# A change to a kernel

A Trainium2 kernel in raw Bass. Each change is traced through the code before it is run; then its result is given, and at the end why.

## The inputs

From the reference program:

~~~python
D_MODEL = 1024
BATCH = 1
SEQ = 256
DEPTH = 2
DEC_BATCH = 8
DEC_SEQ = 8
PAST_LEN = 2048
PAGE_SIZE = 128
D_MIX = 2 * D_MODEL
HG_WIDTH = D_MIX // 2
HG_KDIM = 128
HG_HEADS = HG_WIDTH // HG_KDIM
HG_VDIM = HG_WIDTH // HG_HEADS
HG_CHUNK = 32
LB_FLOOR = 1e-30
M_DINNER = D_MIX - HG_WIDTH
M_HEADDIM = 64
M_HEADS = M_DINNER // M_HEADDIM
M_DSTATE = 128
M_GROUPS = 2
CONV_W = 4
CONV_DIM = M_DINNER + 2 * M_GROUPS * M_DSTATE
M_CHUNK = 64
DT_MIN = 0.001
DT_MAX = 0.1
D_FF = 2816
EPS = 1e-6
PROJ_SIZES = (HG_HEADS * HG_KDIM, HG_HEADS * HG_KDIM, HG_HEADS * HG_VDIM, HG_HEADS * HG_VDIM, M_DINNER, CONV_DIM, M_HEADS)
D_PROJ = sum(PROJ_SIZES)
PROJ_SPLITS = tuple(int(s) for s in np.cumsum(PROJ_SIZES)[:-1])
kernel_name = "hymba_hgrn2_mamba2_macaron_step"
_drawn_inputs = setup_inputs
def setup_inputs(seed: int = 0) -> dict:
    key = jax.random.key(seed)
    ks = jax.random.split(key, 24)
    f32 = jnp.float32
    def nrm(k, shape, fan):
        return jax.random.normal(k, shape, f32) * (fan ** -0.5)
    def gauss(k, shape, s=1.0):
        return jax.random.normal(k, shape, f32) * s
    dt = jnp.exp(jax.random.uniform(ks[9], (DEPTH, M_HEADS), f32) * (math.log(DT_MAX) - math.log(DT_MIN)) + math.log(DT_MIN))
    return {
        "x_prompt": gauss(ks[0], (BATCH, SEQ, D_MODEL)),
        "x_sample": gauss(ks[1], (DEC_BATCH, DEC_SEQ, D_MODEL)),
        "state_hgrn": gauss(ks[2], (DEPTH, DEC_BATCH, HG_HEADS, HG_KDIM, HG_VDIM), 0.5),
        "state_ssm": gauss(ks[3], (DEPTH, DEC_BATCH, M_HEADS, M_HEADDIM, M_DSTATE), 0.5),
        "state_conv": gauss(ks[4], (DEPTH, DEC_BATCH, CONV_W - 1, CONV_DIM)),
        "w_in": nrm(ks[5], (DEPTH, D_MODEL, D_PROJ), D_MODEL),
        "hg_lb_logits": gauss(ks[6], (DEPTH, HG_HEADS * HG_KDIM)),
        "conv_w": nrm(ks[7], (DEPTH, CONV_W, CONV_DIM), CONV_W),
        "conv_b": gauss(ks[8], (DEPTH, CONV_DIM), 0.02),
        "dt_bias": dt + jnp.log(-jnp.expm1(-dt)),
        "a_log": jnp.log(jax.random.uniform(ks[10], (DEPTH, M_HEADS), f32, minval=1.0, maxval=16.0)),
        "d_skip": 1.0 + gauss(ks[11], (DEPTH, M_HEADS), 0.1),
        "hg_norm_w": 1.0 + gauss(ks[12], (DEPTH, HG_WIDTH), 0.05),
        "ssm_norm_w": 1.0 + gauss(ks[13], (DEPTH, M_DINNER), 0.05),
        "w_out": nrm(ks[14], (DEPTH, D_MIX, D_MODEL), D_MIX),
        "ffn1_w_gate": nrm(ks[15], (DEPTH, D_MODEL, D_FF), D_MODEL),
        "ffn1_w_up": nrm(ks[16], (DEPTH, D_MODEL, D_FF), D_MODEL),
        "ffn1_w_down": nrm(ks[17], (DEPTH, D_FF, D_MODEL), D_FF),
        "ffn2_w_gate": nrm(ks[18], (DEPTH, D_MODEL, D_FF), D_MODEL),
        "ffn2_w_up": nrm(ks[19], (DEPTH, D_MODEL, D_FF), D_MODEL),
        "ffn2_w_down": nrm(ks[20], (DEPTH, D_FF, D_MODEL), D_FF),
        "norm_gain": 1.0 + gauss(ks[21], (DEPTH, 6, D_MODEL), 0.05),
    }
def setup_inputs(seed=0):
    import zlib
    import numpy as np
    out = dict(_drawn_inputs(seed))
    spreads = {}
    factors = {}
    for name, (base, spread) in spreads.items():
        noise = np.random.default_rng([zlib.crc32(name.encode()), seed]).standard_normal(out[name].shape)
        drawn = base * np.exp(spread * noise) if base else spread * noise
        out[name] = __import__('jax').numpy.asarray(drawn.astype(out[name].dtype))
    for name, factor in factors.items():
        out[name] = (out[name] * factor).astype(out[name].dtype)
    return out
~~~

## The kernel

This version passes the check below. Parts that the changes do not touch are left out, as marked.

~~~python
from contextlib import ExitStack
import concourse.bass as bass
from concourse import mybir
F32 = mybir.dt.float32
F32R = mybir.dt.float32r
I32 = mybir.dt.int32
U8 = mybir.dt.uint8
ACT = mybir.ActivationFunctionType
ALU = mybir.AluOpType
ds = bass.ds
P = 128
LAYERS = 2
# ... lines 13 to 17 left out
T = SEQ + NS
# ... lines 19 to 23 left out
MH, HD = 16, 64
# ... lines 25 to 61 left out
ROWS = ((slice(0, 128), slice(0, 2)), (slice(0, 64), slice(2, 3)))
class Signal:
    def __init__(self, ctx, nc, name, per_layer, before=0):
        self.sem = ctx.enter_context(nc.semaphore(name))
        self.per_layer, self.before = per_layer, before
    def after(self, l, n):
        return l * self.per_layer + (n + self.before)
# ... lines 69 to 71 left out
def build(nc, a, o, ctx):
    base = (nc.sbuf_base + 31) // 32 * 32
    top = nc.sbuf_usable_end
    def place(name, shape, dtype, at):
        size = 4 if dtype in (F32, F32R, I32) else 1
        n = size
        for s in shape[1:]:
            n *= s
        assert at + n <= top, (name, at + n, top)
        return nc.alloc_sbuf_tensor_at(name, shape, dtype, offset=at), (at + n + 31) // 32 * 32
    at = base
    X, at = place("X", [P, DT_, T], F32, at)
    at_xh = at
    XH, at = place("XH", [P, DT_, T], F32R, at)
    at_xl = at
    XL, at = place("XL", [P, DT_, T], F32R, at)
    at_hh = at
    HH, at = place("HH", [P, FT, T], F32R, at)
    at_hl = at
    HL, at = place("HL", [P, FT, T], F32R, at)
    RAW, at = place("RAW", [P, 2, UNIT], F32, at)
    WH, at = place("WH", [P, 2, UNIT], F32R, at)
    WL, at = place("WL", [P, 2, UNIT], F32R, at)
    IDENT, at = place("IDENT", [P, P], F32, at)
    ONES, at = place("ONES", [P, P], F32, at)
    TRI, at = place("TRI", [P, P], F32, at)
    USTR, at = place("USTR", [P, P], F32, at)
    TRI8, at = place("TRI8", [NS, NS], F32, at)
    USTR8, at = place("USTR8", [NS, NS], F32, at)
    TRI8P, at = place("TRI8P", [NS, P], F32, at)
    MASKC, at = place("MASKC", [P, TREE_END, 32], U8, at)
    BLK4, at = place("BLK4", [NS, NB // 2], F32, at)
    SEL, at = place("SEL", [P, HG, P], F32, at)
    PALL, at = place("PALL", [P, LAYERS, C_END], F32, at)
    PAR, at = place("PAR", [P, C_END], F32, at)
    EPST, at = place("EPST", [P, 1], F32, at)
# ... lines 108 to 118 stand in the diff
    REM, at = place("REM", [P, 4, MH], F32, at)
    DREM, at = place("DREM", [P, 2, MH], F32, at)
    CUMS, at = place("CUMS", [P, 3, MH], F32, at)
    arena = at
    XROW, e = place("XROW", [P, 3, D], F32, arena)
    PROWA, ep = place("PROWA", [NROW_A, LAYERS, P], F32, at_hl)
    PROWB, ep = place("PROWB", [48, LAYERS, P], F32, ep)
    PROWC, ep = place("PROWC", [1, 3, LAYERS, MH], F32, ep)
    LBW, ep = place("LBW", [P, 8, 8], F32, ep)
    IT, e = place("IT", [P, P], I32, e)
    IS, e = place("IS", [P, P], I32, e)
    IX, e = place("IX", [P, P], I32, e)
    FIT, e = place("FIT", [P, P], F32, e)
    FIX, e = place("FIX", [P, P], F32, e)
    FGE, e = place("FGE", [P, 8, P], F32, e)
    IBK, e = place("IBK", [NS, NB], I32, e)
    FB, e = place("FB", [NS, 2, NB], F32, e)
    MASK, e = place("MASK", [P, 8, P], U8, e)
    MS, e = place("MS", [P, DT_, T], F32, arena)
    SQ, e = place("SQ", [P, DT_, T], F32, e)
    at_sg = e
    SG, e = place("SG", [P, 2, 2, T], F32, e)
    HF, e = place("HF", [P, 2, 2, T], F32, e)
    SR, e = place("SR", [P, 2, 2, T], F32, e)
    XN = MS
    YROW, _ = place("YROW", [P, 3, D], F32, at_sg)
    PRE0, e = place("PRE0", [P, HG, T], F32, arena)
# ... lines 146 to 221 left out
    PS = ctx.enter_context(nc.psum_tensor("PS", [P, 8, 512], F32))
# ... lines 223 to 226 left out
    def sig(name, per_layer=0, before=0):
        return Signal(ctx, nc, name, per_layer, before)
# ... lines 229 to 285 left out
    vm_ready = sig("vm_ready", HH_)
    upd_ready = sig("upd_ready", HH_)
    decayed = sig("decayed", HH_)
    snew_ready = sig("snew_ready", HH_)
    qm_ready = sig("qm_ready", 2 * 3)
    qs_ready = sig("qs_ready", HH_)
    yt_ready = sig("yt_ready", HH_)
    o_ready = sig("o_ready", HH_)
    sqo_ready = sig("sqo_ready", HH_)
    ostat_ready = sig("ostat_ready", 2)
    oroot_ready = sig("oroot_ready", 2)
    orinv_ready = sig("orinv_ready", 2)
    obc_ready = sig("obc_ready", 8)
    gor_ready = sig("gor_ready", 8)
    ohg_ready = sig("ohg_ready", HH_, 1)
    ohh_ready = sig("ohh_ready", 2)
    ohl_ready = sig("ohl_ready", 2, 1)
    wdt_in = sig("wdt_in", 16)
    wdt_zero = sig("wdt_zero")
    dsel_ready = sig("dsel_ready")
    ah_ready = sig("ah_ready", 8)
    al_ready = sig("al_ready", 8)
    fs_ready = sig("fs_ready", 2)
    dtp_ready = sig("dtp_ready", 1)
    dtr_ready = sig("dtr_ready", 1)
    dturn_ready = sig("dturn_ready", 1)
    dt_step = sig("dt_step", 20)
# ... lines 313 to 322 stand in the diff
    acc_ready = sig("acc_ready", CT)
    tap_ready = sig("tap_ready", 3 * CT)
    xc_ready = sig("xc_ready", 6)
    cs_ready = sig("cs_ready", 2)
    csturn_ready = sig("csturn_ready", 1)
    co_ready = sig("co_ready", 1)
    co_stored = sig("co_stored", 32)
    xturn_ready = sig("xturn_ready", 3)
    dtx_ready = sig("dtx_ready", 7)
    btok_ready = sig("btok_ready", 3)
    g_ready = sig("g_ready", 2)
    st_used = sig("st_used", PAIRS)
    gm_ready = sig("gm_ready", 3)
    wx_ready = sig("wx_ready", 2)
    bmk_ready = sig("bmk_ready", 2)
    ht1p_ready = sig("ht1p_ready", 1)
    ht1_ready = sig("ht1_ready", 1)
    span_ready = sig("span_ready", 2 * PAIRS)
    seg_ready = sig("seg_ready", PAIRS)
    e_ready = sig("e_ready", 4 * PAIRS)
    st_ready = sig("st_ready", 2 * PAIRS)
    ms_in = tuple(sig(f"ms_in{s}", 16 * n) for s, n in enumerate((3, 3, 2)))
    ms_stored = tuple(sig(f"ms_stored{s}", 16 * n, 16) for s, n in enumerate((3, 3, 2)))
    hts_turned = sig("hts_turned", PAIRS)
    hts_ready = sig("hts_ready", PAIRS)
    y_ready = sig("y_ready", PAIRS)
    cm_ready = sig("cm_ready", 5)
# ... lines 350 to 377 left out
    def _(sp):
# ... lines 379 to 426 left out
                fetch_rows(l, a["w_out"], unit(U_OUT + i), i * 256)
            sp.wait_ge(xc_ready.sem, xc_ready.after(l, 2))
            ssm_state_in(l, 2)
            for i in range(PAIRS):
                ssm_states_out(l, i)
                if i + 3 < PAIRS:
                    ssm_state_in(l, i + 3)
                if i == 4:
                    fetch_rows(l, a["w_out"], unit(U_OUT + 3), 3 * 256)
            for i in range(2):
                fetch_rows(l, a["w_out"], unit(U_OUT + 4, i), i * 512 + 1024)
                fetch_rows(l, a["w_out"], unit(U_OUT + 5, i), i * 512 + 1280)
            ffn(l, U_UP2, U_DOWN2, "ffn2_w_gate", "ffn2_w_up", "ffn2_w_down")
        for c in range(4):
            d = slice(2 * P * c, 2 * P * c + 2 * P)
            sp.wait_ge(yout_ready.sem, 2 * c + 2)
            sp.dma_start(o["y_prompt"][0, :, d].rearrange("(n p) d -> p n d", p=P), YROW[:, 0:2, d]).then_inc(y_stored.sem, 16)
            sp.dma_start(o["y_sample"].rearrange("b t d -> (b t) d")[:, d], YROW[0:NS, 2, d]).then_inc(y_stored.sem, 16)
        sp.wait_ge(y_stored.sem, 128)
    @block.gpsimd
    def _(pool):
        nc.gpsimd.iota(IT[:], pattern=[[1, P]], base=0, channel_multiplier=0).then_inc(iota_done.sem, 1)
        nc.gpsimd.iota(IS[:], pattern=[[0, P]], base=0, channel_multiplier=1).then_inc(iota_done.sem, 1)
        nc.gpsimd.iota(IBK[:], pattern=[[-SL, NB]], base=0, channel_multiplier=1).then_inc(iota_done.sem, 1)
        nc.gpsimd.memset(WDT[:, :, MH:32], 0.0).then_inc(wdt_zero.sem, 1)
        pool.wait_ge(const_step.sem, 8)
        nc.gpsimd.tensor_tensor(DSEL[:], IDENT[:, 0:MH], IDENT[:, 32:32 + MH], ALU.add).then_inc(dsel_ready.sem, 1)
# ... lines 454 to 459 stand in the diff
        def parted_queries(l, g):
            pool.wait_ge(w_ready.sem, w_ready.after(l, g * 16 + 16))
            nc.gpsimd.memset(QM[:], 0.0).then_inc(qm_ready.sem, 1)
            pool.wait_ge(qm_ready.sem, qm_ready.after(l, 3 * g + 1))
            for r in range(2):
                c = slice(SL * r, SL * r + SL)
                nc.gpsimd.tensor_copy(
                    QM[:, r].rearrange("p h (j c) -> p h j c", c=32)[:, :, :, c],
                    W[:, 0, :, SEQ:T].rearrange("p h (j c) -> p h j c", c=2 * SL)[:, :, :, c]).then_inc(qm_ready.sem, 1)
        def hgrn(l, g):
            if g == 0:
                pool.wait_ge(unit_done.sem, unit_done.after(l, U_IN + 1))
                pool.wait_ge(ohl_ready.sem, ohl_ready.after(l, 0))
            else:
                pool.wait_ge(w_ready.sem, w_ready.after(l, 16))
            one = ONES[:, 0:1].rearrange("p (a b) -> p a b", a=1).broadcast_to([P, HG, T])
            nc.gpsimd.tensor_tensor(SUF[:], one, one, ALU.mult).then_inc(hgz_ready.sem, 1)
            nc.gpsimd.memset(APR[:], 0.0).then_inc(hgz_ready.sem, 1)
            nc.gpsimd.memset(ASM[:], 0.0).then_inc(hgz_ready.sem, 1)
            nc.gpsimd.memset(APC[:], 0.0).then_inc(hgz_ready.sem, 1)
            pool.wait_ge(hgz_ready.sem, hgz_ready.after(l, g * 5 + 4))
            nc.gpsimd.memset(VTOK[NS:P, 2, :], 0.0).then_inc(hgz_ready.sem, 1)
            pool.wait_ge(hgz_ready.sem, hgz_ready.after(l, g * 5 + 5))
            for h in range(HG):
                pool.wait_ge(vtok_ready.sem, vtok_ready.after(l, g * 3 + 2))
                if h:
                    pool.wait_ge(upd_ready.sem, upd_ready.after(l, g * 4 + h))
                if g == 1 and h == 0:
                    pool.wait_ge(ohl_ready.sem, ohl_ready.after(l, 1))
                nc.gpsimd.tensor_tensor(VM[:], *blocked(VTOK[0:NS, 2, h * KD:(h + 1) * KD], KD),
                                        ALU.mult).then_inc(vm_ready.sem, 1)
# ... lines 491 to 496 stand in the diff
                nc.gpsimd.tensor_tensor(
                    s[:], s[:],
                    PROJ[g][0][:, h, SEQ + SL - 1:T:SL].rearrange("p (b o) -> p b o", o=1).broadcast_to([P, NB, KD]),
                    ALU.mult).then_inc(decayed.sem, 1)
        def blocked_keys(g):
            nc.gpsimd.tensor_tensor(
                BMK[:], BTOK[0:NS, 2, g * P:(g + 1) * P].rearrange("p (o v) -> p o v", o=1).broadcast_to([NS, NB // 2, P]),
                BLK4[:].rearrange("p (b o) -> p b o", o=1).broadcast_to([NS, NB // 2, P]), ALU.mult).then_inc(bmk_ready.sem, 1)
        def mamba(l):
            pool.wait_ge(xb_ready.sem, xb_ready.after(l, 12))
            pool.wait_ge(upd_ready.sem, upd_ready.after(l, 8))
            nc.gpsimd.tensor_tensor(CS[:, :, 0:3], XB[:, :, SEQ:PADP],
                                    ONES[:, 0:1].rearrange("p (a b) -> p a b", a=1).broadcast_to([P, CT, 3]),
                                    ALU.mult).then_inc(cs_ready.sem, 1)
            nc.gpsimd.tensor_copy(
                CS[:, :, 3:27].rearrange("p c (b j) -> p c b j", j=3),
                XB[:, :, PADP:].rearrange("p c (b j) -> p c b j", j=PADS)[:, :, :, SL:]).then_inc(cs_ready.sem, 1)
            pool.wait_ge(hs_stored[2].sem, hs_stored[2].after(l, 32))
            nc.gpsimd.memset(CM[:], 0.0).then_inc(cm_ready.sem, 1)
            pool.wait_ge(cm_ready.sem, cm_ready.after(l, 1))
            pool.wait_ge(rem_ready.sem, rem_ready.after(l, 3))
            pool.wait_ge(xc_ready.sem, xc_ready.after(l, 6))
            for r in range(2):
                c = slice(SL * r, SL * r + SL)
                nc.gpsimd.tensor_copy(
                    CM[:, :, r].rearrange("p g (j c) -> p g j c", c=32)[:, :, :, c],
                    XC[:, 10:12, SEQ:T].rearrange("p g (j c) -> p g j c", c=2 * SL)[:, :, :, c]).then_inc(cm_ready.sem, 1)
# ... lines 524 to 529 left out
            for j, n in enumerate(TURNS[:2]):
# ... lines 531 to 535 left out
                nc.gpsimd.tensor_tensor(
                    WX[0:tn, n, :].rearrange("p (h d) -> p h d", d=HD),
                    DTX[0:tn, n, :].rearrange("p (h d) -> p h d", d=HD),
                    REM[0:tn, n, :].rearrange("p (h o) -> p h o", o=1).broadcast_to([tn, MH, HD]),
                    ALU.mult).then_inc(wx_ready.sem, 1)
            for i in range(PAIRS):
# ... lines 542 to 545 left out
                nc.gpsimd.tensor_tensor(
                    s[:], s[:],
                    DEC[:, i % 2].rearrange("p (b o) -> p b o", o=1).broadcast_to([P, NB, P]),
# ... lines 549 to 552 left out
        def ffn(l, f):
            def pair(j, par):
                pool.wait_ge(sg_ready.sem, sg_ready.after(l, j) + 1)
                nc.gpsimd.tensor_tensor(SR[:, par], SG[:, par],
                                        RINV[:].rearrange("p (o t) -> p o t", o=1).broadcast_to([P, 2, T]),
# ... lines 558 to 569 left out
    def _(act):
# ... lines 571 to 669 left out
        def projected(l, g, c):
# ... lines 671 to 676 left out
            h = slice(2 * (c % 2), 2 * (c % 2) + 2)
            pre, kf, qf, vf, go = PROJ[g]
            if c < 2:
                if g == 0:
# ... lines 681 to 684 left out
                    h, ps = slice(0, HG), FS[:]
                nc.scalar.activation(pre[:, h], ps, ACT.Sigmoid).then_inc(fsig_ready.sem, 1)
                nc.scalar.activation(kf[:, h], ps, ACT.Sigmoid, scale=-1.0).then_inc(fsig_ready.sem, 1)
            elif c < 4:
                if g == 0 and c == 2:
                    return
                copy(qf[:, h], ps, QSCALE).then_inc(q_ready.sem, 1)
            elif c < 6:
                copy(vf[:, h], ps).then_inc(v_ready.sem, 1)
            else:
                nc.scalar.activation(go[:, h], ps, ACT.Silu).then_inc(go_ready.sem, 1)
            if g:
                split_hi(l, ahead(u))
        def conv_input(l, j):
            u = unit(U_IN + 16 + j)
            act.wait_ge(unit_done.sem, unit_done.after(l, u[1]) + 1)
            if j == 0:
                act.wait_ge(ohl_ready.sem, ohl_ready.after(l, 1))
            copy(XB[:, 2 * j:2 * j + 2, CW - 1:PADP], PS[:, 6:8, 0:SEQ]).then_inc(xb_ready.sem, 1)
            copy(XB[:, 2 * j:2 * j + 2, PADP:].rearrange("p c (b j) -> p c b j", j=PADS)[:, :, :, CW - 1:],
                 PS[:, 6:8, SEQ:T].rearrange("p c (b j) -> p c b j", j=SL)).then_inc(xb_ready.sem, 1)
            split_hi(l, ahead(u))
        def values(l, g):
            for j, n in enumerate(TURNS):
                tn = TILES[n][1]
                act.wait_ge(vturn_ready.sem, vturn_ready.after(l, g * 3 + j + 1))
                copy(VTOK[0:tn, n, :], PS[0:tn, (4, 5, 2)[j], :]).then_inc(vtok_ready.sem, 1)
# ... lines 712 to 718 stand in the diff
                nc.scalar.activation(ACC[q][:, c, 0:CVW], XB[:, k, CW - 1:XBW], ACT.Identity, bias=col(C_CB + k),
                                     scale=col(C_CW + 3 * CT + k)).then_inc(acc_ready.sem, 1)
        def conv_silu(l, q):
            act.wait_ge(tap_ready.sem, tap_ready.after(l, 12 * q + 12))
            nc.scalar.activation(XC[:, 4 * q:4 * q + 4, 0:SEQ], ACC[q][:, :, 0:SEQ], ACT.Silu).then_inc(xc_ready.sem, 1)
            nc.scalar.activation(
                XC[:, 4 * q:4 * q + 4, SEQ:].rearrange("p c (b j) -> p c b j", j=SL),
                ACC[q][:, :, PADP:].rearrange("p c (b j) -> p c b j", j=PADS)[:, :, :, 0:SL], ACT.Silu).then_inc(xc_ready.sem, 1)
        def gate(l, j):
            u = unit(U_IN + 22 + j)
            act.wait_ge(unit_done.sem, unit_done.after(l, u[1]) + 1)
            b = 4 if j == 1 else 6
            nc.scalar.activation(Z[:, 2 * j:2 * j + 2, :], PS[:, b:b + 2, 0:T], ACT.Silu).then_inc(z_ready.sem, 1)
            split_hi(l, ahead(u))
        def tops(l, g):
            act.wait_ge(picked.sem, picked.after(l, (g + 1) * TREE_END))
            for j in range(4):
                p = slice(32 * j, 32 * j + 32)
                copy(APR[p, :, :, p].rearrange("p n h t -> p (n h) t"), APC[p, 0:2].rearrange("p n h t -> p (n h) t")).then_inc(apr_ready.sem, 1)
            for j in range(2):
                p = slice(32 * j, 32 * j + 32)
                copy(ASM[p, :, p], APC[p, 2]).then_inc(apr_ready.sem, 1)
            act.wait_ge(score_ready.sem, score_ready.after(l, g * 8 + 7))
            for j in (0, 2):
                p, c = slice(32 * j, 32 * j + 32), slice(32 * j + 32, 32 * j + 64)
                copy(APR[p, :, :, c].rearrange("p n h t -> p (n h) t"),
                     PS[p, 0, 0:2 * HG * 32].rearrange("p (h t) -> p h t", t=32)).then_inc(apr_ready.sem, 1)
# ... lines 746 to 818 left out
        def mamba(l):
# ... lines 820 to 827 left out
            for r in (slice(0, MH), slice(32, 32 + MH)):
                copy(CUMT[r, :], PS[r, 0, 0:T]).then_inc(cum_ready.sem, 1)
            for r, n in ROWS:
                copy(CUMS[r, n], PS[r, 1, 64:112].rearrange("p (n h) -> p n h", h=MH)[:, n]).then_inc(cum_ready.sem, 1)
# ... lines 832 to 841 left out
            def decays(i):
# ... lines 843 to 850 left out
                for h in range(2):
                    r = slice(HD * h, HD * h + HD)
# ... lines 853 to 933 left out
        for c in range(4):
            d = slice(2 * P * c, 2 * P * c + 2 * P)
# ... lines 936 to 939 left out
    def _(dve):
        V = nc.vector
        def split_lo(l, u):
            slot, n, _ = u
            dve.wait_ge(hi_ready.sem, hi_ready.after(l, n) + 1)
            V.tensor_tensor(WL[:, slot, :], RAW[:, slot, :], WH[:, slot, :].bitcast(F32), ALU.subtract).then_inc(lo_ready.sem, 1)
# ... lines 946 to 959 left out
        V.tensor_tensor(FIT[:], IT[:], IS[:], ALU.subtract).then_inc(const_step.sem, 1)
        dve.wait_ge(const_step.sem, 4)
        V.tensor_copy(FIX[:], IX[:]).then_inc(const_step.sem, 1)
        V.tensor_scalar(IDENT[:], FIT[:], 0.0, None, ALU.is_equal).then_inc(const_step.sem, 1)
# ... lines 964 to 976 left out
        V.tensor_copy(MASK[:, 0], IDENT[:]).then_inc(const_step.sem, 1)
        V.tensor_tensor(MASK[:, 1:8], FGE[:, 0:7], FGE[:, 1:8], ALU.subtract).then_inc(const_step.sem, 1)
# ... lines 979 to 983 left out
        for j in range(4):
            p = slice(32 * j, 32 * j + 32)
            V.tensor_copy(MASKC[p], MASK[p, 0:TREE_END, p])
        for h in range(2):
            r, c = slice(32 * h, 32 * h + 32), slice(4 * h, 4 * h + 4)
            V.tensor_tensor(BLK4[r], FB[r, 0, c], FB[r, 1, c], ALU.subtract).then_inc((const_step, consts_done)[h].sem, 1)
# ... lines 990 to 1001 left out
        for h in range(2):
            r = slice(HD * h, HD * h + HD)
# ... lines 1004 to 1009 left out
        V.tensor_tensor(LBW[:, 3], LBW[:, 0], LBW[:, 2], ALU.subtract).then_inc(lb_step.sem, 1)
        V.tensor_tensor(LBW[:, 4], LBW[:, 1], LBW[:, 2], ALU.subtract).then_inc(lb_step.sem, 1)
        dve.wait_ge(params_done.sem, 9)
        def lower_bounds():
# ... lines 1014 to 1022 left out
            V.tensor_tensor(LBW[:, 0], LBW[:, 3], LBW[:, 3], ALU.subtract).then_inc(lb_step.sem, 1)
            dve.wait_ge(lb_step.sem, 9)
            V.tensor_tensor(LBW[:, 1], LBW[:, 5], LBW[:, 3], ALU.subtract).then_inc(lb_step.sem, 1)
# ... lines 1026 to 1030 left out
        def pre_norm(l):
            dve.wait_ge(rinv_ready.sem, rinv_ready.after(l, 3))
            def low(c):
                dve.wait_ge(xh_ready.sem, xh_ready.after(l, SPLIT_AT[1] + c + 1))
                V.tensor_tensor(XL[:, 2 * c:2 * c + 2], XN[:, 2 * c:2 * c + 2], XH[:, 2 * c:2 * c + 2].bitcast(F32),
                                ALU.subtract).then_inc(xl_ready.sem, 1)
# ... lines 1037 to 1044 left out
        def low_gained(l, i, n):
# ... lines 1046 to 1051 left out
            V.scalar_tensor_tensor(lo[:, k], X[:, k], gain(l, 2 * i, k), hi[:, k].bitcast(F32), ALU.mult, ALU.subtract
# ... lines 1053 to 1084 left out
        def ffn(l, f, up, down):
            def pair(j, par, hl, gate, up_):
# ... lines 1087 to 1089 left out
                V.tensor_tensor(SG[:, par], PS[:, 4 * par:4 * par + 2, 0:T],
                                RINV[:].rearrange("p (o t) -> p o t", o=1).broadcast_to([P, 2, T]), ALU.mult).then_inc(gr_ready.sem, 1)
# ... lines 1092 to 1097 left out
                V.tensor_tensor(HL[:, hl, :], HF[:, par], HH[:, hl, :].bitcast(F32), ALU.subtract).then_inc(hl_ready.sem, 1)
# ... lines 1099 to 1101 left out
            pair(11 * f + 10, 0, slice(20, 22), unit(up + 20), unit(up + 21))
# ... lines 1103 to 1116 left out
        def last(half, m):
            return (half[:, :, m - 1:m] if len(half.shape) == 3 else half[:, :, :, m - 1:m]).broadcast_to(list(half.shape))
        def pick(l, g, i):
            b = 3 * (i % 2)
            q = V.copy_predicated(APC[:, 0:2].rearrange("p n h t -> p (n h) t"), MASKC[:, i:i + 1, :].broadcast_to([P, 2 * HG, 32]),
                                  PS[:, b, 0:2 * HG * 32].rearrange("p (h t) -> p h t", t=32))
            if i < 4:
                q = V.copy_predicated(APC[0:NS, 2], MASKC[0:NS, i:i + 1, :].broadcast_to([NS, HG, 32]),
# ... lines 1125 to 1152 left out
        def hgrn(l, g):
# ... lines 1154 to 1216 left out
            c = slice(4 * g, 4 * g + 4)
            V.tensor_tensor(HL[:, c, :], SQO[:], HH[:, c, :].bitcast(F32), ALU.subtract).then_inc(ohl_ready.sem, 1)
            beside(15)
        def first_projected(l):
            dve.wait_ge(unit_done.sem, unit_done.after(l, U_IN + 2))
            for c in range(2):
                V.tensor_tensor(FS[:, 2 * c:2 * c + 2], PS[:, 2 * c:2 * c + 2, 0:T],
                                RINV[:].rearrange("p (o t) -> p o t", o=1).broadcast_to([P, 2, T]), ALU.mult).then_inc(fs_ready.sem, 1)
        def dt_first(l):
            dve.wait_ge(dturn_ready.sem, dturn_ready.after(l, 1))
            for r, n in ROWS:
                V.tensor_tensor(DTW[r, 0, n], PS[r, 0, T:T + 48].rearrange("p (n h) -> p n h", h=MH)[:, n],
                                PAR[r, C_DTB:C_DTB + MH].rearrange("p (o h) -> p o h", o=1).broadcast_to([r.stop, n.stop - n.start, MH]),
                                ALU.add).then_inc(dt_step.sem, 1)
            dve.wait_ge(dt_step.sem, dt_step.after(l, 2))
            for r, n in ROWS:
                V.scalar_tensor_tensor(DTW[r, 1, n], DTW[r, 0, n], -1.0, DTW[r, 0, n], ALU.mult, ALU.min).then_inc(dt_step.sem, 1)
        def dt_rest(l):
            def step(k, f):
                dve.wait_ge(dt_step.sem, dt_step.after(l, 2 * k))
                for r, n in ROWS:
                    f(r, n).then_inc(dt_step.sem, 1)
            dve.wait_ge(dt_exp.sem, dt_exp.after(l, 4))
            step(2, lambda r, n: V.tensor_scalar(DTW[r, 1, n], DTW[r, 2, n], 1.0, -1.0, ALU.add, ALU.add))
            step(3, lambda r, n: V.tensor_scalar(DTW[r, 4, n], DTW[r, 1, n], 1e-30, None, ALU.max))
            step(4, lambda r, n: V.reciprocal(DTW[r, 4, n], DTW[r, 4, n]))
            step(5, lambda r, n: V.tensor_tensor(DTW[r, 3, n], DTW[r, 3, n], DTW[r, 4, n], ALU.mult))
            step(6, lambda r, n: V.scalar_tensor_tensor(DTW[r, 3, n], DTW[r, 1, n], 0.0, DTW[r, 3, n], ALU.is_equal, ALU.add))
            step(7, lambda r, n: V.tensor_tensor(DTW[r, 3, n], DTW[r, 3, n], DTW[r, 2, n], ALU.mult))
            step(8, lambda r, n: V.scalar_tensor_tensor(DTT[r, n], DTW[r, 0, n], 0.0, DTW[r, 3, n], ALU.max, ALU.add))
            step(9, lambda r, n: V.tensor_tensor(
                AT[r, n], DTT[r, n],
                PAR[r, C_A:C_A + MH].rearrange("p (o h) -> p o h", o=1).broadcast_to([r.stop, n.stop - n.start, MH]), ALU.mult))
# ... lines 1250 to 1256 stand in the diff
                for h in range(2):
                    q = V.tensor_scalar(ST[:, i % 2, n, h] if n < 2 else STS[0:NS, i % 2, h], PS[0:tn, 4 + h, t0:t0 + tn],
                                        CUMS[0:tn, n, 2 * i + h:2 * i + h + 1], 0.0, ALU.subtract, ALU.min)
                if n:
# ... lines 1261 to 1266 stand in the diff
            spans(l, 0)
            dve.wait_ge(rem_ready.sem, rem_ready.after(l, 3))
            V.tensor_tensor(DREM[:, 0], DTT[:, 0, :], REM[:, 3, :], ALU.mult).then_inc(dtx_ready.sem, 1)
            V.tensor_tensor(DREM[:, 1], DTT[:, 1, :], REM[:, 1, :], ALU.mult).then_inc(dtx_ready.sem, 1)
            def scaled(out, j, tn, by):
                b = 3 if j == 1 else 0
                V.tensor_tensor(out.rearrange("p (h d) -> p h d", d=HD),
                                PS[0:tn, b:b + 2, :].rearrange("p b (h d) -> p (b h) d", d=HD),
                                by.rearrange("p (h o) -> p h o", o=1).broadcast_to([tn, MH, HD]),
                                ALU.mult).then_inc(dtx_ready.sem, 1)
            for j, n in enumerate(TURNS):
                tn = TILES[n][1]
                dve.wait_ge(xturn_ready.sem, xturn_ready.after(l, j + 1))
                scaled(DTX[0:tn, n, :], j, tn, DTT[0:tn, n, :])
                if j == 0:
                    dve.wait_ge(dtx_ready.sem, dtx_ready.after(l, 2))
                    scaled(WXB[:], j, tn, DREM[:, 0])
                if j == 2:
                    scaled(WX[:, 1, :], j, tn, DREM[:, 1])
            for j, n in enumerate(TURNS):
                tn = TILES[n][1]
                dve.wait_ge(g_ready.sem, g_ready.after(l, 2 if j == 2 else 1))
                tri = TRI if n < 2 else TRI8
                b, c = ((6, 0), (6, 2 * P), (7, 0))[j]
                V.tensor_tensor(GM[0:tn, n, :, 0:tn], PS[0:tn, b, c:c + 2 * P].rearrange("p (g t) -> p g t", g=2)[:, :, 0:tn],
                                tri[:].rearrange("p (o t) -> p o t", o=1).broadcast_to([tn, 2, tn]), ALU.mult).then_inc(gm_ready.sem, 1)
            dve.wait_ge(gm_ready.sem, gm_ready.after(l, 3))
            def weigh(i):
# ... lines 1295 to 1297 left out
                V.tensor_tensor(s, s, GM[:, 0:2, g:g + 1, :].broadcast_to([P, 2, 2, P]), ALU.mult).then_inc(st_ready.sem, 1)
                if 3 <= i < 7:
# ... lines 1300 to 1302 left out
                    c = slice(512 * (i - 3), 512 * (i - 3) + 512)
                    q = V.tensor_tensor(WL[:, slot, c], RAW[:, slot, c], WH[:, slot, c].bitcast(F32), ALU.subtract)
# ... lines 1305 to 1308 left out
                V.tensor_tensor(s, s, GM[0:NS, 2, g:g + 1, 0:NS].broadcast_to([NS, 2, NS]), ALU.mult).then_inc(st_ready.sem, 1)
# ... lines 1310 to 1337 left out
            for c in range(4):
# ... lines 1339 to 1341 left out
                V.tensor_tensor(HL[:, 8 + 2 * c:10 + 2 * c, :], Z[:, 2 * c:2 * c + 2], HH[:, 8 + 2 * c:10 + 2 * c, :].bitcast(F32),
                                ALU.subtract).then_inc(yl_ready.sem, 1)
            for i in range(4, 9):
                split_lo(l, unit(U_OUT + i))
        for l in range(LAYERS):
# ... lines 1347 to 1357 left out
            for c in range(8):
                if c == 1:
                    first_projected(l)
                if c == 2:
                    u = unit(U_IN + 2)
                    dve.wait_ge(unit_done.sem, unit_done.after(l, u[1]) + 1)
                    V.scalar_tensor_tensor(QF0[:, 0:2], PS[:, 4:6, 0:T], QSCALE,
                                           RINV[:].rearrange("p (o t) -> p o t", o=1).broadcast_to([P, 2, T]), ALU.mult, ALU.mult
# ... lines 1366 to 1385 left out
    def _(pe):
        def hold_clock(bank, count):
            for _ in range(count):
                q = pe.matmul(PS[:, bank, T:T + P], IDENT[:], IDENT[:], start=True, stop=True)
# ... lines 1390 to 1395 left out
        for n, (t0, tn) in enumerate(TILES):
            pe.wait_ge(x_rows_in[min(n, 1)].sem, 32 if n else 16)
            for k in range(DT_):
                c = (k % 4) * P
                q = pe.transpose(PS[:, 2 * n + k // 4, c:c + tn], XROW[0:tn, n, k * P:(k + 1) * P], IDENT[0:tn, 0:tn])
            q.then_inc(x_turned.sem, 1)
        pe.wait_ge(params_in.sem, 16 * 9)
        for l in range(LAYERS):
            pe.transpose(PS[:, 6, l * NROW_A:(l + 1) * NROW_A], PROWA[:, l, :], IDENT[0:NROW_A, 0:NROW_A])
            pe.transpose(PS[:, 7, l * 48:(l + 1) * 48], PROWB[:, l, :], IDENT[0:48, 0:48])
# ... lines 1406 to 1508 left out
            lhs, rhs = (PROJ[g][1][:], PROJ[g][2][:]) if i == 0 else (W[:, i % 2], W[:, i % 2])
            for n, (t0, tn) in enumerate(TILES if i < 4 else TILES[:2]):
                for h in range(HG):
                    for j, c0 in STRIPS[i][:tn // 32]:
                        c = (n * HG + h) * cn
                        q = pe.matmul(PS[32 * j:32 * j + 32, b, c:c + cn],
                                      lhs[:, h, t0 + 32 * j:t0 + 32 * j + 32], rhs[:, h, t0 + c0:t0 + c0 + cn], start=True, stop=True)
            q.then_inc(score_ready.sem, 1)
        def turn(src, n, bank, sem):
            t0, tn = TILES[n]
            for h in range(HG):
                q = pe.transpose(PS[0:tn, bank, h * KD:(h + 1) * KD], src[:, h, t0:t0 + tn], IDENT[:])
            q.then_inc(sem.sem, 1)
        def first_heads(l):
            for c in range(8):
                if c == 4:
                    pe.wait_ge(dt_step.sem, dt_step.after(l, 2))
                    pe.wait_ge(fs_ready.sem, fs_ready.after(l, 2))
                if c == 6:
                    pe.wait_ge(q_first.sem, q_first.after(l, 1))
                if c == 7:
                    pe.wait_ge(q_ready.sem, q_ready.after(l, 1))
                if c == 0:
                    by_arrival(l, unit(U_IN), (0, 1), 1)
                elif c < 3:
                    by_columns(l, unit(U_IN + c), (2 * c, 2 * c + 1), HH, HL)
                elif c == 3:
                    pe.wait_ge(xl_ready.sem, xl_ready.after(l, SPLIT_AT[2]))
# ... lines 1537 to 1543 stand in the diff
                    half_unit(l, unit(U_IN + c), 7, 1)
                else:
                    by_columns(l, unit(U_IN + c), (2 * (c % 4), 2 * (c % 4) + 1))
                if c == 2:
                    pe.wait_ge(wdt_in.sem, wdt_in.after(l, 16))
                    pe.wait_ge(xn_ready.sem, xn_ready.after(l, 8))
                    pe.wait_ge(rinv_ready.sem, rinv_ready.after(l, 3))
                    pe.wait_ge(wdt_zero.sem, 1)
                    for k in range(DT_):
                        j = 32 * (k % 4)
                        q = pe.matmul(PS[j:j + 32, 7, 0:T], WDT[:, k], XN[:, k], start=(k < 4), stop=(k >= 4))
                    q.then_inc(dtp_ready.sem, 1)
        def evacuated(l, u):
            return ((go_ready, 2), (fsig_ready, 4), (fsig_ready, 6), (q_ready, 2), (q_ready, 3), (v_ready, 3), (v_ready, 4), (go_ready, 3),
                    (go_ready, 4), *((xb_ready, 2 * j + 2) for j in range(6)))[u]
        def hgrn(l, g):
            def beside(place):
                for j, half in HALVES[place]:
                    if j <= LAST_UNIT[g]:
                        u = 8 * g + j
                        if half == 0:
                            s, n = evacuated(l, u)
                            pe.wait_ge(s.sem, s.after(l, n))
                        half_unit(l, unit(U_IN + 8 + u), 6 + half, half)
            pe.wait_ge(v_ready.sem, v_ready.after(l, g * 2 + 2))
            if g == 0:
                pe.wait_ge(go_ready.sem, go_ready.after(l, 1))
            if g:
# ... lines 1572 to 1591 left out
            if g == 1:
                for c in range(3):
                    q = pe.transpose(PS[:, 5, c * 96:(c + 1) * 96], CROW[:, c * P:(c + 1) * P], IDENT[0:96, 0:96])
# ... lines 1595 to 1603 left out
            for n, s in enumerate((sp1_ready, sp2_ready)):
# ... lines 1605 to 1607 left out
                for h in range(HG):
                    c = slice(h * KD, (h + 1) * KD)
# ... lines 1610 to 1612 left out
            for h in range(HG):
                c = slice(h * KD, (h + 1) * KD)
# ... lines 1615 to 1624 left out
                for r in range(2):
                    for j in range(4):
                        p = slice(32 * j, 32 * j + 32)
# ... lines 1628 to 1635 left out
                for b in range(2):
                    r = slice(32 * b, 32 * b + 32)
# ... lines 1638 to 1641 left out
                pe.matmul(PS[:, h, SEQ:T].rearrange("p (j c) -> p j c", c=2 * SL), YT[:, h % 2],
                          IDENT[:].rearrange("p (j c) -> p j c", c=32)[:, :, 0:2 * SL], start=False, stop=True,
# ... lines 1644 to 1651 left out
            pe.wait_ge(orinv_ready.sem, orinv_ready.after(l, g + 1))
            for h in range(HG):
                if h > 1:
                    pe.wait_ge(gor_ready.sem, gor_ready.after(l, g * 4 + h - 1))
                pe.matmul(PS[:, 4 + h % 2, 0:T], SEL[:, h], RTO[:], start=True, stop=True).then_inc(obc_ready.sem, 1)
                if h % 2:
                    beside(14 + h // 2)
        def mamba(l):
            for s in range(2):
                pe.wait_ge(gor_ready.sem, gor_ready.after(l, 7 + s))
                half_unit(l, unit(U_IN + 23), 4 + s, s)
            pe.wait_ge(ohg_ready.sem, ohg_ready.after(l, 8))
            pe.wait_ge(dt_step.sem, dt_step.after(l, 20))
            for n, (t0, tn) in enumerate(TILES):
                u = USTR if n < 2 else USTR8
                pe.matmul(PS[0:tn, 1, n * MH:(n + 1) * MH], u[:], AT[0:tn, n, :], start=True, stop=True)
            pe.matmul(PS[:, 1, 3 * MH:4 * MH], USTR[:], AT[:, 0, :], start=True, stop=False)
            pe.matmul(PS[:, 1, 3 * MH:4 * MH], ONES[:], AT[:, 1, :], start=False, stop=True)
            for n, (t0, tn) in enumerate(TILES):
                tri = TRI if n < 2 else TRI8
                pe.matmul(PS[0:tn, 1, (4 + n) * MH:(5 + n) * MH], tri[:], AT[0:tn, n, :], start=True, stop=True)
                for r in range(2):
                    q = pe.matmul(PS[32 * r:32 * r + MH, 0, t0:t0 + tn], AT[0:tn, n, :], tri[:], start=True, stop=True)
            q = pe.matmul(PS[:, 1, 7 * MH:8 * MH], TRI8P[:], AT[0:NS, 2, :], start=True, stop=True)
            q.then_inc(remp_ready.sem, 1)
            def running_sums(i):
                if i:
# ... lines 1679 to 1691 stand in the diff
            q.then_inc(csturn_ready.sem, 1)
            pe.wait_ge(z_ready.sem, z_ready.after(l, 2))
            running_sums(0)
            pe.wait_ge(z_ready.sem, z_ready.after(l, 3))
            def turned(j):
                t0, tn = TILES[TURNS[j]]
                b, bb = (3, 5) if j == 1 else (0, 2)
                for k in range(10):
                    c = (k % 4) * P
                    q = pe.transpose(PS[0:tn, (b + k // 4) if k < 8 else bb, c:c + P], XC[:, k, t0:t0 + tn], IDENT[:])
                q.then_inc(xturn_ready.sem, 1)
            half_unit(l, unit(U_IN + 25), 6, 0)
            pe.wait_ge(co_ready.sem, co_ready.after(l, 1))
            pe.wait_ge(xc_ready.sem, xc_ready.after(l, 6))
            turned(0)
            half_unit(l, unit(U_IN + 25), 7, 1)
            pe.wait_ge(span_ready.sem, span_ready.after(l, 2))
            pe.wait_ge(e_ready.sem, e_ready.after(l, 4))
            turned(1)
            pe.wait_ge(dtx_ready.sem, dtx_ready.after(l, 4))
            pe.wait_ge(btok_ready.sem, btok_ready.after(l, 1))
            turned(2)
            pe.wait_ge(z_ready.sem, z_ready.after(l, 4))
            for j, n in enumerate(TURNS):
                t0, tn = TILES[n]
                b, c = ((6, 0), (6, 2 * P), (7, 0))[j]
                for g in range(2):
# ... lines 1719 to 1731 left out
            def weighted_back(i):
                pe.wait_ge(yx_ready.sem, yx_ready.after(l, 4 * i + 4))
                pe.matmul(PS[:, 0, P:SEQ], YX[:, 0].rearrange("p h d -> p (h d)"), IDENT[:], start=False, stop=True,
                          skip_group_check=True)
                pe.matmul(PS[:, 0, SEQ:T].rearrange("p (j c) -> p j c", c=2 * SL), YX[:, 1].rearrange("p h d -> p (h d)"),
                          IDENT[:].rearrange("p (j c) -> p j c", c=32)[:, :, 0:2 * SL], start=False, stop=True,
                          skip_group_check=True).then_inc(y_ready.sem, 1)
            for i in range(PAIRS):
                g = i // 4
                cc = slice(i * P, (i + 1) * P)
# ... lines 1742 to 1744 left out
                for b in range(NB):
                    q = pe.transpose(PS[:, 6 + b // 4, (b % 4) * P:(b % 4 + 1) * P], SIN[i % 3][:, b], IDENT[:])
# ... lines 1747 to 1760 left out
                for b in range(2):
                    r = slice(32 * b, 32 * b + 32)
# ... lines 1763 to 1769 left out
                for r in range(2):
                    for j in range(4):
                        p = slice(32 * j, 32 * j + 32)
# ... lines 1773 to 1819 left out
        for c in range(4):
            pe.wait_ge(x_ready.sem, x_ready.after(LAYERS, 0) - 6 + 2 * c)
            for kk in range(2):
                for n, (t0, tn) in enumerate(TILES):
                    d = n * 2 * P + kk * P if n < 2 else kk * P
                    q = pe.transpose(PS[0:tn, 2 * c + n // 2, d:d + P], X[:, 2 * c + kk, t0:t0 + tn], IDENT[:])
# ... lines 1826 to 1844 left out
~~~

## The check

Each version is built for the chip and then run in the instruction-level simulator with its race detector on. The run must end, and the outputs must be finite and agree with the reference within bounds. A version can fail by a data race, a semaphore race, a deadlock, NaN or inf, wrong values, a read of memory that it has not written, or a refusal by the build. The simulator fills memory that was never written with NaN and refuses most reads of bytes that still belong to an earlier tile.

## Change 1, to the kernel above

~~~diff
--- before.py
+++ after.py
@@ -108,11 +108,12 @@
     FREE, at = place("FREE", [P, 1], F32, at)
     FREEV, at = place("FREEV", [P, 1], F32, at)
     at_cumt = at
-    CUMT, at = place("CUMT", [32 + MH, T], F32, at)
+    CUMT, at = place("CUMT", [32 + MH, T], F32R, at)
     DTR, _ = place("DTR", [P, T], F32, at_cumt)
     RINV, at = place("RINV", [P, T], F32, at)
     WDT, at = place("WDT", [P, DT_, 32], F32, at)
     DSEL, at = place("DSEL", [P, MH], F32, at)
+    PICK, at = place("PICK", [32 + MH, MH], F32R, at)
     DTT, at = place("DTT", [P, 3, MH], F32, at)
     DTW, at = place("DTW", [P, 5, 3, MH], F32, at)
     AT, at = place("AT", [P, 3, MH], F32, at)
@@ -313,10 +314,10 @@
     dt_exp = sig("dt_exp", 4)
     remp_ready = sig("remp_ready", 1)
     rem_ready = sig("rem_ready", 3)
-    cum_ready = sig("cum_ready", 4)
+    cum_ready = sig("cum_ready", 5)
     crow_in = sig("crow_in", 16)
     cturn_ready = sig("cturn_ready", 1)
-    zeros_ready = sig("zeros_ready", 1)
+    zeros_ready = sig("zeros_ready", 2)
     pads_ready = sig("pads_ready", 3)
     xb_ready = sig("xb_ready", 12)
     z_ready = sig("z_ready", 4)
@@ -454,6 +455,8 @@
         for j in (2, 3):
             pool.wait_ge(dsel_ready.sem, j - 1)
             nc.gpsimd.tensor_tensor(DSEL[:], DSEL[:], IDENT[:, 32 * j:32 * j + MH], ALU.add).then_inc(dsel_ready.sem, 1)
+        pool.wait_ge(dsel_ready.sem, 3)
+        nc.gpsimd.tensor_copy(PICK[:], DSEL[0:32 + MH]).then_inc(dsel_ready.sem, 1)
         def blocked(src, n):
             return (src.rearrange("p (o v) -> p o v", o=1).broadcast_to([NS, NB // 2, n]),
                     BLK4[:].rearrange("p (b o) -> p b o", o=1).broadcast_to([NS, NB // 2, n]))
@@ -491,6 +494,8 @@
                 if h == 0:
                     parted_queries(l, g)
                 if g == 1 and h == 0:
+                    pool.wait_ge(dturn_ready.sem, dturn_ready.after(l, 1))
+                    nc.gpsimd.memset(CUMT[0:32].bitcast(F32), 0.0).then_inc(zeros_ready.sem, 1)
                     nc.gpsimd.memset(XB[:, :, 0:CW - 1], 0.0).then_inc(zeros_ready.sem, 1)
                 pool.wait_ge(qs_ready.sem, qs_ready.after(l, g * 4 + h + 1))
                 s = HSIN[g][h % 3]
@@ -712,7 +717,7 @@
         def newest_tap(l, q):
             if q == 0:
                 act.wait_ge(pads_ready.sem, pads_ready.after(l, 3))
-                act.wait_ge(zeros_ready.sem, zeros_ready.after(l, 1))
+                act.wait_ge(zeros_ready.sem, zeros_ready.after(l, 2))
             act.wait_ge(xb_ready.sem, xb_ready.after(l, 4 * q + 4))
             for c in range(4):
                 k = 4 * q + c
@@ -1250,7 +1255,7 @@
         def spans(l, i):
             dve.wait_ge(seg_ready.sem, seg_ready.after(l, i + 1))
             if i == 0:
-                dve.wait_ge(cum_ready.sem, cum_ready.after(l, 4))
+                dve.wait_ge(cum_ready.sem, cum_ready.after(l, 5))
             if i > 1:
                 dve.wait_ge(st_used.sem, st_used.after(l, i - 1))
             for n, (t0, tn) in enumerate(TILES):
@@ -1261,6 +1266,10 @@
                     q.then_inc(span_ready.sem, 1)
         def mamba(l):
             for q in (1, 2):
+                if q == 2:
+                    dve.wait_ge(cum_ready.sem, cum_ready.after(l, 2))
+                    r = slice(32, 32 + MH)
+                    V.tensor_tensor(CUMT[r, :], PS[r, 0, 0:T], CUMT[r, :].bitcast(F32), ALU.subtract).then_inc(cum_ready.sem, 1)
                 for j in range(3):
                     older_tap(l, q, j)
                 split_lo(l, ahead(unit(U_IN + 22 + q)))
@@ -1537,7 +1546,7 @@
                     half_unit(l, unit(U_IN + c), 6, 0)
                     pe.wait_ge(dtr_ready.sem, dtr_ready.after(l, 1))
                     pe.wait_ge(fs_ready.sem, fs_ready.after(l, 1))
-                    pe.wait_ge(dsel_ready.sem, 3)
+                    pe.wait_ge(dsel_ready.sem, 4)
                     for n, (t0, tn) in enumerate(TILES):
                         q = pe.matmul(PS[0:tn, 0, T + n * MH:T + (n + 1) * MH], DTR[:, t0:t0 + tn], DSEL[:], start=True, stop=True)
                     q.then_inc(dturn_ready.sem, 1)
@@ -1679,13 +1688,12 @@
                     pe.wait_ge(span_ready.sem, span_ready.after(l, 2 * i))
                     pe.wait_ge(e_ready.sem, e_ready.after(l, 4 * i))
                 for h in range(2):
-                    r = slice(32 * h, 32 * h + MH)
-                    c = 32 * h + 2 * i + h
-                    q = pe.matmul(PS[:, 4 + h, 0:T], IDENT[r, c:c + 1].broadcast_to([MH, P]), CUMT[r, :], start=True, stop=True)
+                    c = 2 * i + h
+                    q = pe.matmul(PS[:, 4 + h, 0:T], PICK[:, c:c + 1].broadcast_to([32 + MH, P]), CUMT[:], start=True, stop=True)
                 q.then_inc(seg_ready.sem, 1)
             pe.wait_ge(z_ready.sem, z_ready.after(l, 1))
             by_columns(l, unit(U_IN + 24), (6, 7))
-            pe.wait_ge(cum_ready.sem, cum_ready.after(l, 4))
+            pe.wait_ge(cum_ready.sem, cum_ready.after(l, 5))
             pe.wait_ge(cs_ready.sem, cs_ready.after(l, 2))
             for c in range(CT):
                 q = pe.transpose(PS[0:27, c // 4, (c % 4) * P:(c % 4 + 1) * P], CS[:, c, :], IDENT[:])
~~~

### Trace

1. The hunks in order.
 - Placement: CUMT becomes F32R with the same shape, and PICK [48, 16] F32R is added.
 - Signals: cum_ready 4→5 per layer, zeros_ready 1→2.
 - Pool setup: PICK is copied from DSEL, as a fourth dsel_ready increment.
 - Pool hgrn at g=1, h=0: a wait on dturn_ready, then a memset of CUMT[0:32].
 - Act `newest_tap`: waits for zeros_ready 2.
 - Vector `spans`: waits for cum_ready 5.
 - Vector `mamba`, q=2: waits for cum_ready 2, then subtracts CUMT[32:48] from bank 0.
 - PE: dsel_ready 4, cum_ready 5, and `running_sums` with one K=48 matmul per h into banks 4 and 5.

2. Space. T is 256+64=320. CUMT stays at 1280 bytes per partition, so the DTR alias at `at_cumt` still covers exactly those bytes. PICK adds 16*4=64 bytes, a multiple of 32, so later offsets move by 64 and stay aligned. The total cannot be formed, because arena lines are left out.

3. What does PICK hold? DSEL starts as IDENT[:, 0:16] + IDENT[:, 32:48], then gains offsets 64 and 96. Within rows 0:48, column c is 1 at rows c and 32+c and 0 elsewhere. Rows 16:32 are all zero. For i=0, c is 0 and 1; for i=3, 6 and 7; for i=7, 14 and 15, all within 16 columns. The product is therefore CUMT[c] + CUMT[32+c].

4. Is PICK written before it is read? Pool waits for dsel_ready 3, which only the j=3 addition supplies after values 1 and 2. The copy raises it to 4. PE waits for 4 in `first_heads`, long before `running_sums`. The semaphore is not per layer and PICK is written once. Both of the copy's operands are SBUF on partitions 0:48, so Pool never touches PSUM. This closes on `pe.wait_ge(dsel_ready.sem, 4)`.

5. Does the arithmetic still give the running sum? PE computes the same matmul into PS[0:16, 0] and PS[32:48, 0]. Act copies both into CUMT with F32R rounding (cum 1 and 2). Vector then makes rows 32:48 equal to PS minus the rounded copy. Rows 0:16 carry the high part, rows 32:48 the low part, and weights of exactly 1 add them. Only the rounding of the residual is lost, the same split that WH/WL and HH/HL use. `spans` subtracts the unrounded CUMS; the remaining difference is a rounding of a small residual, so no gross error follows.

6. Rows 16:32 have weight zero, but NaN times zero would still be NaN. Who writes them? The added Pool memset covers 0:32. Through `.bitcast(F32)` it writes zero bits, which are the same in either type. Rows 0:16 are overwritten later by Act, and 32:48 by Act and then Vector. All 48 rows are defined.

7. Can the memset destroy DTR, which shares the bytes? PE reads `DTR[:, t0:t0 + tn]` in the dt turn and increments dturn_ready on the last of those matmuls. Pool waits for dturn_ready.after(l,1). The Trainium skill's TensorE page states that matmuls complete in program order, so that increment covers all three. In layer 1 the layer-0 value of 1 cannot meet a wait for 2. The turn belongs to `first_heads`, well before head group 1, and needs no Pool work from that group, so no cycle forms here.

8. Is the memset ordered before Act's CUMT copy? Pool increments zeros_ready twice, once after CUMT and once after XB. `newest_tap(q=0)` waits for after(l,2): 2 in layer 0, 4 in layer 1. Both increments must have landed, and nothing else is shown incrementing this semaphore. Vector's mamba begins at q=1, so q=0 taps precede it. The call site on Act is left out; tap order places it before the cumulative copies. PE's read of rows 16:32 inherits the order through cum_ready 5.

9. Two engines now increment cum_ready. Can the wait at 2 be met wrongly? Vector increments only after that wait, so the first two of a layer come from Act's CUMT copies. In layer 1 the wait is 7, and the base 5 needs all of layer 0. Afterwards Act adds two for CUMS and Vector one, in any order, but the printed waiters ask for 5, reachable only with all of them. A surviving wait at 3 or 4 would be ambiguous; none is printed.

10. Bank 0 during the subtraction. Vector reads PS[32:48, 0] after both Act copies have finished. Act's next reads are of bank 1. PE meanwhile writes banks 6 and 7 through `by_columns`; its next bank 0 write, the CS transposes, waits for cum_ready 5. Neither the two readers nor the writer overlap on bank 0. The subtraction has one PSUM input and one SBUF input, both from partition 32, and the output exactly overlays its own input.

11. Could the new Vector wait deadlock? It needs Act's copies, which depend on remp_ready. PE reaches that after gor_ready, unit U_IN+23, ohg_ready 8 and dt_step 20. `dt_rest` is not inside Vector's mamba before this point, so it has already been issued. None of these needs the q=2 taps. A `conv_silu(l, 2)` placed by Act before the copies would close a cycle. Those Act lines are left out, so nothing printed forms it.

12. Reuse across layers. Layer 1's DTR writer follows dtp_ready, whose matmuls PE issues after all of layer 0's `running_sums`. The new Vector access finished before cum_ready 5, so it precedes those too. PICK is never rewritten.

13. Legality of the matmul. Both operands are F32R, K=48 starts at partition 0, the stationary side is 128 columns by a zero step as IDENT's was, and 320 output columns fit one bank. Each is a single start/stop group. Whether the builder objects to zeros written as F32 under an F32R operand, the Trainium skill does not say; the two rounded parts and PICK are written as F32R.

14. Forecast: no fault follows from the printed lines. The riskiest access is Vector's in-place subtraction from bank 0, closed by cum_ready 2 ahead of it and cum_ready 5 on PE behind it. What remains open is Act's hidden order and the builder's view of the memset.

Verdict before the run: it passes the check (chance of passing: 76 in 100).

### Result

The version passed the check.

## Why change 1 passed

A near version read memory that it had not written, or went out of bounds:

~~~text
RuntimeError: Attempt to read data for sbuf tensor CUMT_72 (id: 29) accessed memory that's potentially conflicting with
  - DTR_73 (line 81, 
~~~

From that version to this one:

~~~diff
--- before.py
+++ after.py
@@ -318,5 +318,5 @@
     crow_in = sig("crow_in", 16)
     cturn_ready = sig("cturn_ready", 1)
-    zeros_ready = sig("zeros_ready", 1)
+    zeros_ready = sig("zeros_ready", 2)
     pads_ready = sig("pads_ready", 3)
     xb_ready = sig("xb_ready", 12)
@@ -495,4 +495,6 @@
                     parted_queries(l, g)
                 if g == 1 and h == 0:
+                    pool.wait_ge(dturn_ready.sem, dturn_ready.after(l, 1))
+                    nc.gpsimd.memset(CUMT[0:32].bitcast(F32), 0.0).then_inc(zeros_ready.sem, 1)
                     nc.gpsimd.memset(XB[:, :, 0:CW - 1], 0.0).then_inc(zeros_ready.sem, 1)
                 pool.wait_ge(qs_ready.sem, qs_ready.after(l, g * 4 + h + 1))
@@ -716,5 +718,5 @@
             if q == 0:
                 act.wait_ge(pads_ready.sem, pads_ready.after(l, 3))
-                act.wait_ge(zeros_ready.sem, zeros_ready.after(l, 1))
+                act.wait_ge(zeros_ready.sem, zeros_ready.after(l, 2))
             act.wait_ge(xb_ready.sem, xb_ready.after(l, 4 * q + 4))
             for c in range(4):
@@ -1545,5 +1547,5 @@
                     pe.wait_ge(dtr_ready.sem, dtr_ready.after(l, 1))
                     pe.wait_ge(fs_ready.sem, fs_ready.after(l, 1))
-                    pe.wait_ge(dsel_ready.sem, 3)
+                    pe.wait_ge(dsel_ready.sem, 4)
                     for n, (t0, tn) in enumerate(TILES):
                         q = pe.matmul(PS[0:tn, 0, T + n * MH:T + (n + 1) * MH], DTR[:, t0:t0 + tn], DSEL[:], start=True, stop=True)
~~~

The new matmul reads `CUMT[:]`, all 48 rows, where the old code read only rows 0:16 and 32:48. Act's two copies fill just those two bands. Rows 16:32 have zero weight in `PICK`, yet they are read. CUMT stands at `at_cumt`, the same bytes as `DTR`, which covers all 128 partitions, so rows 16:32 would still belong to DTR.

The line that keeps this right is `nc.gpsimd.memset(CUMT[0:32].bitcast(F32), 0.0)`. Before it, the wait on `dturn_ready` lets PE finish reading DTR. After it, `zeros_ready.after(l, 2)` in `newest_tap` orders it before Act's copies into rows 0:16, likely, since Act's call order is left out.

The near version lacked this memset, its wait and the second `zeros_ready` increment. The message names a read of `CUMT_72` that conflicts with `DTR_73`; the reader is likely the `running_sums` matmul. The deciding rule is the check's: most reads of bytes that still belong to an earlier tile are refused, this matmul's among them, whatever weight they get.

The near version also waited for `dsel_ready` 3 instead of 4, which leaves the `PICK` copy outside that wait. The message does not concern this gap; that gap alone is not run.

On a chip. No chip run of this version is shown, and a pass in the simulator leaves that open.

The trace in hindsight. The forecast was right. Step 6 decided it: it asked who writes rows 16:32 and named the memset. It argued from NaN; the bytes in fact held DTR data, an alias that step 2 noted and step 7 guarded only against early overwrite.

Recounted: 320 columns, 1280 bytes, 64 bytes for PICK, and 2+2+1=5 increments of cum_ready all hold. 

Step 8's order of taps before copies and step 11's placing of `dt_rest` and `conv_silu` rested on left-out lines. The pass settles, for the checker, the doubts on Act's hidden order and on the builder's acceptance of the F32 memset under an F32R tile.

To carry over. When a change widens a matmul operand across a partition gap in a buffer that aliases another, check that every gap row is written under the new name after the old tile's last read, even where its weight is zero.
